# A change to a kernel

A Trainium2 kernel in raw Bass. Each change is traced through the code before it is run; then its result is given, and at the end why.

## The inputs

From the reference program:

~~~python
D_MODEL = 1024
BATCH = 1
SEQ = 256
DEPTH = 2
D_MIX = D_MODEL
HG_HEADS = 4
HG_DK = 128
HG_DV = 128
HG_W = HG_HEADS * HG_DV
HG_CHUNK = 64
NSA_HEADS = 8
NSA_KV_HEADS = 2
NSA_DH = 64
NSA_G = NSA_HEADS // NSA_KV_HEADS
NSA_W = NSA_HEADS * NSA_DH
KV_W = NSA_KV_HEADS * NSA_DH
CMP_BLOCK = 32
CMP_STRIDE = 16
CMP_HIDDEN = 128
SLC_BLOCK = 64
SLC_TOPK = 16
SLC_Q_BLOCK = 64
WINDOW = 512
Q_BLOCK = 128
FORCE_SCORE = 1e4
ROPE_THETA = 500000.0
ROPE_DIM = NSA_DH // 4
PLE_DIM = 256
RMS_EPS = 1e-6
IN_SPLITS = (HG_W,) * 5 + (NSA_W,) + (KV_W,) * 6 + (3 * NSA_HEADS, NSA_W)
IN_COLS = 5 * HG_W + NSA_W + 6 * KV_W + 3 * NSA_HEADS + NSA_W
N_EVEN = (DEPTH + 1) // 2
N_ODD = DEPTH // 2
LRU_WIDTH = D_MODEL // 2
LRU_HEADS = 8
LRU_HEAD_DIM = LRU_WIDTH // LRU_HEADS
LRU_CONV = 4
LRU_C = 8.0
LRU_MIN_RAD = 0.9
LRU_MAX_RAD = 0.999
SC_WIDTH = D_MODEL // 2
SC_CONV = 3
EVEN_IN = 2 * LRU_WIDTH + 3 * SC_WIDTH
SGU_WIDTH = D_MODEL // 2
SGU_HEADS = 8
CHUNK = 128
FOX_HEADS = 8
def setup_inputs(seed=0):
    out = dict(first_inputs(seed))
    for name, value in second_inputs(seed + 1).items():
        if name != "x":
            out[name + "_2"] = value
    return out
def setup_inputs(seed=0):
    import zlib
    import numpy as np
    out = dict(_drawn_inputs(seed))
    spreads = {}
    factors = {'hgrn_onorm_g': 4.602,
     'nsa_qnorm_g': 8.0,
     'nsa_knorm_g': 8.0,
     'cmp_pe': 4.902,
     'ple_norm_g': 5.378,
     'lru_ba_2': 8.0,
     'lru_bx_2': 5.257,
     'sgu_norm_2': 5.59,
     'fox_bf_2': 4.945,
     'sgu_b_2': 2.892}
    for name, (base, spread) in spreads.items():
        noise = np.random.default_rng([zlib.crc32(name.encode()), seed]).standard_normal(out[name].shape)
        drawn = base * np.exp(spread * noise) if base else spread * noise
        out[name] = __import__('jax').numpy.asarray(drawn.astype(out[name].dtype))
    for name, factor in factors.items():
        out[name] = (out[name] * factor).astype(out[name].dtype)
    return out
~~~

## The kernel

This version passes the check below. Parts that the changes do not touch are left out, as marked.

~~~python
from contextlib import ExitStack
import numpy as np
import concourse.bass as bass
from concourse import mybir
P = 128
T = 256
NT = T // P
D = 1024
ND = D // P
DEPTH = 2
HALF = 512
NH4 = HALF // P
# ... lines 13 to 21 left out
SLOTS = 3
PANEL = 2048
# ... lines 24 to 61 left out
    at = 0
# ... lines 63 to 117 left out
    def put(key, src, c0, n, split=True):
# ... lines 119 to 134 left out
LOADS, LOAD_NO, SPLIT_NO = panel_plan()
LANDED = []
# ... lines 137 to 140 left out
def build(nc, a, out):
    fills = {}
    bank_fills = [0] * 8
    with ExitStack() as ctx:
        def sb(name, cols, dt=F32):
            return ctx.enter_context(nc.sbuf_tensor(name, [P, cols], dt))
        sems = {}
        def sem(name):
            if name not in sems:
                sems[name] = ctx.enter_context(nc.semaphore(name))
            return sems[name]
        PS = ctx.enter_context(nc.psum_tensor("ps", [P, 4096], F32))
        ps = [PS[:, 512 * b:512 * (b + 1)] for b in range(8)]
        psum_full = [sem(f"psum_full{b}") for b in range(8)]
        psum_free = [sem(f"psum_free{b}") for b in range(8)]
        panel_landed = [sem(f"panel_landed{s}") for s in range(SLOTS)]
# ... lines 157 to 161 left out
        def v3(t, n, off=0):
            w = t.shape[1] - off
            return t[:, off:off + w].rearrange("p (n w) -> p n w", n=n)
        H = sb("residual", ND * T)
        XP = sb("input_parts", 2 * ND * T, F32R)
        XH, XL = XP[:, 0:ND * T], XP[:, ND * T:2 * ND * T]
        SQ = sb("squares", ND * T)
        RAW = sb("panels", SLOTS * PANEL)
        HI, LO = sb("panels_high", SLOTS * PANEL, F32R), sb("panels_low", SLOTS * PANEL, F32R)
# ... lines 171 to 185 left out
        AD = sb("decay_diag", 1024)
# ... lines 187 to 205 left out
        U0L = nc.alloc_sbuf_tensor_at("first_unscaled_low", [P, ND * T], F32R, offset=first_low_at)
        SC = sb("cmp_scores", 256)
        SS = sb("small", 256)
        PCT = sb("cmp_probs_t", 256)
        VCB = sb("cmp_values", 512)
        HID = sb("cmp_hidden", 64)
        HIDV = sb("cmp_hidden_rep", P)
        KC = sb("cmp_k", 64)
        KCZ = sb("cmp_k_padded", 64)
# ... lines 215 to 220 stand in the diff
        raw, high_slots, low_slots = ([t[:, s * PANEL:(s + 1) * PANEL] for s in range(SLOTS)] for t in (RAW, HI, LO))
        def const(name):
            at, n = CONST_COLS[name]
            return CN[:, at:at + n]
        def vec(name, n=0, m=1):
            at = VEC_AT[name] + n
            return VC[:, at:at + m]
        h3, xf3, sq3, xh3, xl3 = (v3(t, ND) for t in (H, XF, SQ, XH, XL))
        x_parts = XP[:, :].rearrange("p (s c t) -> p s c t", s=2, c=ND)
        ident = const("ident")
# ... lines 231 to 233 left out
        ad = AD[:, :].rearrange("p (h n t) -> p h n t", h=4, n=NT)
        ac = v3(AC, 4)
        vh = v3(VH, NT)
# ... lines 237 to 243 left out
        at = 0
# ... lines 245 to 252 left out
        vrows = v3(QN, 8)
        FINAL, OUT, TS = UK[:, :], KZ, SS[:, 0:8]
        def panel_size(n):
            name, l, *r = LOADS[n][0]
            return {"vv0": NKH * VV, "vv1": NKH * VV, "ff": ND * 8}.get(name, PANEL)
# ... lines 258 to 260 left out
        def free(name):
            return psum_free[fills[name][0]]
# ... lines 263 to 265 left out
        def bank(name):
            return ps[fills[name][0]]
# ... lines 268 to 294 left out
        sq_ready, sq_folded = sem("squares_ready"), sem("squares_folded")
# ... lines 296 to 314 left out
        cmp_shift_ready, cmp_exp_ready, cp_ready = (sem("cmp_shifted_ready"), sem("cmp_exp_ready"),
                                                    sem("cmp_probs_ready"))
        nmax_ready = sem("neg_max_ready")
        exps_ready = sem("exps_ready")
        p_ready = sem("probs_ready")
        sig_ready, gate_tanh_ready = sem("gate_sigmoids_ready"), sem("gate_tanh_ready")
# ... lines 321 to 326 stand in the diff
        down_done, half_done = sem("ffn_down_done"), sem("half_by_token_done")
        out_stored = sem("out_stored")
        gain_landed, token_out = sem("final_gain_landed"), sem("out_by_token_ready")
        token_squares, token_squares_added = sem("out_squares_ready"), sem("out_squares_added")
        token_rinv = sem("out_rinv_ready")
        dve_step, act_step = sem("vector_step"), sem("scalar_step")
        BF = sb("forget_bias", 1)
        glu = [v3(t, 4) for t in (SG, HZ)]
        ones, head_ones = const("ones"), const("head_ones")
# ... lines 336 to 339 left out
        unscaled_no = {n: i for i, n in enumerate(gains)}
# ... lines 341 to 345 left out
        ul, uh = ([U[:, (s * ND + c) * T:(s * ND + c + 1) * T] for c in range(ND)] for s in range(2))
        sums = [v3(t, 4) for t in (KQ, FG)]
# ... lines 348 to 350 left out
        GH, GL = sb("ffn_hidden_high", 1024, F32R), sb("ffn_hidden_low", 1024, F32R)
        first_uh = [(GH, GL)[c // 4][:, (c % 4) * T:(c % 4 + 1) * T] for c in range(ND)]
        first_ul = [U0L[:, c * T:(c + 1) * T] for c in range(ND)]
        hidden = [v3(VH[:, par * 512:(par + 1) * 512], 2) for par in range(2)]
        gh3, gl3 = ([v3(t[:, par * 512:(par + 1) * 512], 2) for par in range(2)] for t in (GH, GL))
        block = ctx.enter_context(nc.Block())
        @block.tensor
        def _(pe):
# ... lines 359 to 366 left out
            def done(name, ins):
                order_of[name] = len(order_of)
                ins.then_inc(psum_full[fills[name][0]], 1)
                last_done[0] = name
# ... lines 371 to 386 left out
            def landed(key):
                n = LOAD_NO[key]
                pe.wait_ge(panel_landed[n % SLOTS], LANDED[n])
            def split(key):
                pe.wait_ge(low_ready, SPLIT_NO[key] + 1)
            def raw_panel(key, nk=ND, n=512):
                return raw[LOAD_NO[key] % SLOTS][:, 0:nk * n].rearrange("p (k n) -> p k n", k=nk)
# ... lines 394 to 409 left out
            def small_chunk(dst, w3, col, x3, nk=ND, m=P):
                for k in range(nk):
                    ins = pe.matmul(dst, w3[:, k, col:col + m], x3[:, k, :], start=(k == 0), stop=(k == nk - 1))
                return ins
# ... lines 414 to 428 left out
            def first_two(names, b, keys, nidx, sum_bank=0, sum_at=None):
                x = [(uh[k], ul[k]) if nidx in gains else (xh3[:, k, :], xl3[:, k, :]) for k in range(ND)]
                for i in range(2):
# ... lines 432 to 445 left out
                    if names:
                        done(names[i], ins)
# ... lines 448 to 450 left out
            def tokens(names, b, keys, cols=HALF, between=None, normed=False):
                for n in range(NT):
                    begin(names[n], b + n)
                for h, key in enumerate(keys):
# ... lines 455 to 457 left out
                    for n in range(NT):
                        ins = by_token(ps[b + n][:, 0:cols], parts(key, NKH, cols), n, h)
                        if h == 1:
                            done(names[n], ins)
# ... lines 462 to 469 left out
            def norm_sum(nidx, b=0, quarters=range(4)):
                for g in quarters:
                    if g == 0:
                        begin(f"ms{nidx}", b)
                    pe.wait_ge(sq_ready, 4 * nidx + g + 1)
                    for c in (2 * g, 2 * g + 1):
                        ins = pe.matmul(ps[b][:, 0:T], ones, sq3[:, c, :], start=(c == 0), stop=(c == ND - 1))
                    if g == 3:
                        done(f"ms{nidx}", ins)
# ... lines 479 to 487 stand in the diff
            pe.wait_ge(ident_landed, 16)
            pe.wait_ge(gain_rows_landed, 16)
            begin("gain", 5)
            done("gain", pe.transpose(ps[5][:, 0:16], vrows[0:16, 0, :], ident[0:16, 0:16]))
            for h in range(2):
                pe.wait_ge(x_landed[h], 16)
                for g in (2 * h, 2 * h + 1):
                    b = (0, 3, 4, 7)[g]
                    begin(f"x{g}", b)
                    for j in range(4):
                        c, n = 2 * g + j // 2, j % 2
                        ins = pe.transpose(ps[b][:, j * P:(j + 1) * P], xt[:, n, c * P:(c + 1) * P], ident)
                    done(f"x{g}", ins)
            def turn_vectors():
# ... lines 502 to 504 left out
                for g in range((NVT + 3) // 4):
                    b = (0, 7)[g]
                    begin(f"vec{g}", b)
                    for j in range(min(4, NVT - 4 * g)):
                        r = min(P, NVEC - (4 * g + j) * P)
                        ins = pe.transpose(ps[b][:, j * P:j * P + r], vrows[0:r, 4 * g + j, :], ident[0:r, 0:r])
                    done(f"vec{g}", ins)
            def first_four():
                for i, (name, key) in enumerate((f"{w}{g}", (f"{w}{g}", 0)) for w in ("hf", "hq") for g in range(2)):
# ... lines 514 to 517 left out
                    for k in range(ND):
# ... lines 519 to 530 left out
                    done(f"{name}_0", ins)
# ... lines 532 to 534 left out
            def scores(tag, u, q, keys, forget=None):
# ... lines 536 to 544 left out
                for r in range(2):
                    diagonal = ps[b[r]][:, 0:512].rearrange("p (n s) -> p n s", n=2)[:, :, 0:P]
                    ins = pe.matmul(diagonal, IDB[:, :], NGB[:, :].unsqueeze(1).to_broadcast([P, 2, P]),
                                    start=False, stop=True, skip_group_check=True)
                    if forget is None:
                        done(f"{tag}S{r}_{u}", ins)
                if forget is not None:
# ... lines 552 to 558 stand in the diff
                bb = pidx % 2
                pe.wait_ge(p_ready, pidx + 1)
                begin(f"{tag}A{u}", 6)
                for r in range(2):
                    pe.transpose(ps[6][:, r * T:r * T + P], probs[bb][0][:, r, :], ident)
                    ins = pe.transpose(ps[6][:, r * T + P:(r + 1) * T], probs[bb][1][:, r, 0:P], ident)
                done(f"{tag}A{u}", ins)
                begin(f"{tag}B{u}", 7)
                for r in range(2):
                    ins = pe.transpose(ps[7][:, r * P:(r + 1) * P], probs[bb][1][:, r, P:T], ident)
                done(f"{tag}B{u}", ins)
            def values(tag, u, pidx, vals, o, start, close=None):
# ... lines 571 to 578 left out
                if close:
                    done(close, ins)
            def output(tag, l):
                for g in range(4):
# ... lines 583 to 585 left out
                    for ks in (range(0, 4), range(4, ND)):
                        for j in range(2):
                            for k in ks:
                                if g == 0:
                                    pe.wait_ge(y_ready, 4 * l + k // 2 + 1)
                                ins = product3(ps[b][:, j * T:(j + 1) * T],
                                               [t[:, k, j * P:(j + 1) * P] for t in parts(key)],
                                               tuple(t[:, k * T:(k + 1) * T] for t in ((GH, GL) if k < 4 else (XH, XL))),
                                               k == 0 and j == 0, True, skip_group_check=True)
                    done(f"{tag}{g}", ins)
# ... lines 596 to 599 left out
            for l in range(DEPTH):
# ... lines 601 to 870 left out
                for g in range(4):
# ... lines 872 to 875 left out
                    for j in range(2):
                        ins = small_chunk(ps[b][:, j * T:(j + 1) * T], raw_panel(("pp", l), 2, 1024),
                                          (2 * g + j) * P, ptr[:, l], nk=2)
                    done(f"pp{g}_{l}", ins)
# ... lines 880 to 885 left out
            for l in range(DEPTH):
                L = DEPTH + l
                todo = noting(L)
                if l == 0:
                    def panels(*names):
                        for name, b in names:
                            for g in range(2):
                                two_chunks(f"{name}{g}", b + g, (f"{name}{g}", L),
                                           normed=nidx if (name, g) == ("ga", 0) else None)
                    first_two(["xa0", "xa1"], (1, 2), [("xa0", L), ("xa1", L)], nidx, 0, (0, 7))
                    panels(("ga", 5))
                    pe.wait_ge(bd_landed, 64)
                    for name, w, b in (("lr", 0, (7, 0)), ("li", 512, (1, 2))):
                        for g in range(2):
# ... lines 900 to 905 left out
                            done(f"{name}{g}", ins)
                    panels(("cp", 3), ("vb", 5), ("bp", 1))
                    normed_last[nidx] = "bp1"
                else:
                    first_two(["fq0", "fq1"], (1, 2), [("fq0", L), ("fq1", L)], nidx, 0, (1, 2))
                    for g in range(2):
# ... lines 912 to 918 stand in the diff
                    pe.wait_ge(sgu_landed, 16)
                    for g in range(2):
                        begin(f"wt{g}", (7, 2)[g])
                        for j in range(4):
                            hd = 4 * g + j
                            ins = pe.transpose(ps[(7, 2)[g]][:, j * P:(j + 1) * P],
                                               PT[:, hd * P:(hd + 1) * P], ident)
                        done(f"wt{g}", ins)
                    todo(("wt",))
                    for g in range(2):
# ... lines 929 to 940 stand in the diff
                        begin(f"sg{g}", b)
                        for j in range(2):
                            for n in range(NT):
                                for r in range(2):
                                    hd = 4 * g + 2 * j + r
                                    s = j * T + n * P
                                    ins = pe.matmul(ps[b][64 * r:64 * r + 64, s:s + P],
                                                    QN[:, n * 512 + hd * 64:n * 512 + (hd + 1) * 64],
                                                    AD[:, hd * P:(hd + 1) * P], start=True, stop=True)
                        done(f"sg{g}", ins)
# ... lines 951 to 963 left out
                    def output_rows(g, ks):
                        key, b = (f"wo{g}", L), out_banks[g]
# ... lines 966 to 968 left out
                        for j in range(2):
                            for k in ks:
                                pe.wait_ge(y_ready, 4 * L + k // 2 + 1)
# ... lines 972 to 974 left out
                        if ks[-1] == ND - 1:
                            done(f"wm_{l}_{g}", ins)
# ... lines 977 to 1110 left out
        def _(act):
            steps = [0]
            def link(ins):
                steps[0] += 1
                ins.then_inc(act_step, 1)
                act.wait_ge(act_step, steps[0])
            def f(dst, src, func, **kw):
                return nc.scalar.activation(dst, src, func, **kw)
            def copy_out(name, dst, src):
                full(act, name)
                nc.scalar.copy(dst, src).then_inc(free(name), 1)
            def high_part(n, slot, size=PANEL, when=None, landed=None):
                if landed is None:
                    landed = LANDED[n]
                act.wait_ge(panel_landed[n % SLOTS], landed)
                if when is not None:
                    act.wait_ge(*when)
                nc.scalar.copy(high_slots[slot][:, 0:size], raw[n % SLOTS][:, 0:size]).then_inc(high_ready, 1)
# ... lines 1129 to 1142 left out
            def input_high(nidx, chunks=range(ND)):
                for c in chunks:
                    act.wait_ge(xf_ready, 8 * nidx + c + 1)
                    nc.scalar.copy(xh3[:, c, :], xf3[:, c, :]).then_inc(xh_ready, 1)
# ... lines 1147 to 1159 left out
            def square(g):
                f(sq3[:, 2 * g:2 * g + 2, :], h3[:, 2 * g:2 * g + 2, :], ACT.Square).then_inc(sq_ready, 1)
            def squares(nidx, ready, between=None, quarters=range(4)):
                if 3 in quarters and nidx not in gains:
                    log_exp()
                for g in quarters:
# ... lines 1166 to 1168 left out
                    f(sq3[:, 2 * g:2 * g + 2, :], h3[:, 2 * g:2 * g + 2, :], ACT.Square).then_inc(sq_ready, 1)
# ... lines 1170 to 1173 left out
            def norm(nidx):
                full(act, f"ms{nidx}")
                f(RINV[:, :], bank(f"ms{nidx}")[:, 0:T], ACT.Ln, bias=EPSC[:, 0:1],
                  scale=1.0 / D).then_inc(free(f"ms{nidx}"), 1)
                drained(act, f"ms{nidx}")
# ... lines 1179 to 1181 left out
            def head_rinv(names, dst, width, n):
                for j, name in enumerate(names):
                    full(act, name)
                    w = n // len(names)
                    f(dst[:, j * w:(j + 1) * w], bank(name)[:, 0:w], ACT.Ln, bias=EPSC[:, 0:1],
                      scale=1.0 / width).then_inc(free(name), 1)
                drained(act, names[-1])
                return f(dst, dst, ACT.Exp, scale=-0.5)
            def exps(tag, u, pidx):
# ... lines 1191 to 1194 left out
                for r in range(2):
# ... lines 1196 to 1200 left out
                    ins.then_inc(free(name), 1)
# ... lines 1202 to 1214 left out
            for g in range(4):
# ... lines 1216 to 1219 left out
                if g == 0:
                    act.wait_ge(half_landed, 16)
                    nc.scalar.copy(high_slots[0][:, 0:PANEL // 2], raw[0][:, 0:PANEL // 2]).then_inc(half_high, 1)
                if g == 2:
                    act.wait_ge(panel_landed[0], 16)
                    nc.scalar.copy(high_slots[0][:, PANEL // 2:], raw[0][:, PANEL // 2:]).then_inc(high_ready, 1)
                    high_from[0] = -1
                    next_high[0] = 1
            def first_squares(g):
                drained(act, f"x{g}")
                f(sq3[:, 2 * g:2 * g + 2, :], h3[:, 2 * g:2 * g + 2, :], ACT.Square).then_inc(sq_ready, 1)
# ... lines 1231 to 1242 left out
            f(RINV[:, :], bank("ms0")[:, 0:T], ACT.Ln, bias=EPSC[:, 0:1], scale=1.0 / D).then_inc(free("ms0"), 1)
# ... lines 1244 to 1250 left out
            for l in range(DEPTH):
# ... lines 1252 to 1284 left out
                for place, step, *arg in agenda[l]:
# ... lines 1286 to 1295 left out
                    elif step == "copy":
                        name, dst = f"{arg[0]}_{l}", dest[arg[0]]
                        copy_out(name, dst, bank(name)[:, 0:dst.shape[1]])
                        if arg[0] == "nq1":
                            drained(act, name)
                            f(SQ[:, 0:1024], QN[:, :], ACT.Square).then_inc(qsq_ready, 1)
                    elif step == "blocks":
# ... lines 1303 to 1309 left out
                        ins.then_inc(free(name), 1)
# ... lines 1311 to 1315 left out
                    elif step == "gates":
                        for n in range(NT):
# ... lines 1318 to 1320 left out
                            f(gates[:, n, :], bank(name)[:, 2 * P:VV], ACT.Exp, scale=-1.0).then_inc(free(name), 1)
# ... lines 1322 to 1330 left out
                    elif step == "k_pad":
# ... lines 1332 to 1338 left out
                        ins.then_inc(free(name), 1)
# ... lines 1340 to 1352 left out
                    elif step == "o_square":
# ... lines 1354 to 1356 left out
                        f(SQ[:, 0:1024], QP[:, :], ACT.Square).then_inc(osq_ready, 1)
# ... lines 1358 to 1362 left out
                    elif step == "cmp_softmax":
                        act.wait_ge(cmp_shift_ready, l + 1)
                        f(SC[:, :], SC[:, :], ACT.Exp).then_inc(cmp_exp_ready, 1)
# ... lines 1366 to 1396 left out
                for g in range(4):
# ... lines 1398 to 1400 left out
                    f(Y[:, s], bank(name)[:, :], ACT.Sigmoid).then_inc(free(name), 1)
# ... lines 1402 to 1406 left out
            for l in range(DEPTH):
                if l == 0:
# ... lines 1409 to 1423 left out
                    for g in range(2):
                        full(act, f"ga{g}")
                        f(SG[:, g * 512:(g + 1) * 512], bank(f"ga{g}")[:, :],
                          ACT.Gelu_apprx_tanh).then_inc(free(f"ga{g}"), 1)
                        split_after(f"ga{g}")
                    for name, dst, bias in (("lr", HZ, "lru_ba_2"), ("li", NZ, "lru_bx_2")):
                        for g in range(2):
# ... lines 1431 to 1435 left out
                            ins.then_inc(free(f"{name}{g}"), 1)
# ... lines 1437 to 1465 left out
                else:
# ... lines 1467 to 1478 left out
                    for g in range(2):
# ... lines 1480 to 1482 left out
                        nc.scalar.copy(kz[64:128, g, 1, :, :], src[64:128]).then_inc(free(f"fk{g}"), 1)
# ... lines 1484 to 1488 left out
                    for place, step, *arg in agenda[DEPTH + l]:
# ... lines 1490 to 1493 left out
                        elif step == "zg":
                            for n in range(NT):
                                full(act, f"zg{n}")
                                f(QN[:, n * 512:(n + 1) * 512], bank(f"zg{n}")[:, :],
                                  ACT.Gelu_apprx_tanh).then_inc(free(f"zg{n}"), 1)
# ... lines 1499 to 1512 left out
                        elif step == "zu":
                            g = arg[0]
                            full(act, f"zu{g}")
                            f(SG[:, g * 512:(g + 1) * 512], bank(f"zu{g}")[:, :],
                              ACT.Gelu_apprx_tanh).then_inc(free(f"zu{g}"), 1)
# ... lines 1518 to 1564 left out
                def last_round(i):
# ... lines 1566 to 1574 left out
                    taps(0, i, 1, v3(ps[2], 2)).then_inc(taps_ready, 1)
# ... lines 1576 to 1613 left out
        def _(dve):
            steps = [0]
            V = nc.vector
            def step(ins):
                steps[0] += 1
                ins.then_inc(dve_step, 1)
            def settle():
                dve.wait_ge(dve_step, steps[0])
            def link(ins):
                step(ins)
                settle()
            def wide(col, shape):
                return col.to_broadcast(shape)
            def normed(nidx, gain, g0):
# ... lines 1628 to 1630 left out
                def chunk_low(c):
                    dve.wait_ge(xh_ready, 8 * nidx + c + 1)
                    V.tensor_tensor(xl3[:, c, :], xf3[:, c, :], xh3[:, c, :].bitcast(F32),
                                    ALU.subtract).then_inc(xn_ready, 1)
# ... lines 1635 to 1641 left out
            def unscaled_low(nidx, g):
                for c in (2 * g, 2 * g + 1):
                    dve.wait_ge(uh_ready, 8 * unscaled_no[nidx] + c + 1)
                    V.scalar_tensor_tensor(ul[c], h3[:, c, :], vec(gains[nidx][0], gains[nidx][1] + c),
                                           uh[c].bitcast(F32), ALU.mult, ALU.subtract).then_inc(u_ready, 1)
# ... lines 1647 to 1652 left out
            def scale_out(name, dst, factor=None):
                full(dve, name)
                scaled(dst, bank(name)[:, :], factor).then_inc(free(name), 1)
            def mixed_low(m, i):
# ... lines 1657 to 1659 left out
                V.tensor_tensor(low[:, s], Y[:, s], high[:, s].bitcast(F32), ALU.subtract).then_inc(y_ready, 1)
            def low_part(n, slot, count, size=PANEL):
                dve.wait_ge(high_ready, count)
                V.tensor_tensor(low_slots[slot][:, 0:size], raw[n % SLOTS][:, 0:size], high_slots[slot][:, 0:size].bitcast(F32),
                                ALU.subtract).then_inc(low_ready, 1)
            next_low = [0]
            def split_low(place, most=len(SPLIT_KEYS)):
                while next_low[0] < most and next_low[0] in high_from and high_from[next_low[0]] <= place:
                    q = next_low[0]
                    n = LOAD_NO[SPLIT_KEYS[q]]
                    low_part(n, q % SLOTS, q + 1, panel_size(n))
# ... lines 1671 to 1683 left out
            def normalise(tag, u, pidx, gate=None):
# ... lines 1685 to 1692 left out
                for n in range(NT):
                    w = (n + 1) * P
                    ins = V.tensor_tensor(probs[bb][n], probs[bb][n],
                                          s4[:, 2 * n:2 * n + 2].unsqueeze(2).to_broadcast([P, 2, w]), ALU.mult)
                ins.then_inc(p_ready, 1)
            def fold(nidx, g):
# ... lines 1699 to 1708 stand in the diff
                V.tensor_tensor(H[:, s], H[:, s], bank(name)[:, :], ALU.add).then_inc(free(name), 1)
            def add_odd_output(nidx):
                add_quarter("wm_1_0", 0)
                split_after("wm_1_0")
                unscaled_low(nidx, 0)
                add_quarter("wm_1_1", 1)
# ... lines 1715 to 1753 left out
            def first_unscaled_low(g):
                dve.wait_ge(uh_ready, 2 * g + 2)
                for c in (2 * g, 2 * g + 1):
                    V.scalar_tensor_tensor(first_ul[c], bank(f"x{g}")[:, (c % 2) * T:(c % 2 + 1) * T], vec("norm_g", c),
                                           first_uh[c].bitcast(F32), ALU.mult, ALU.subtract).then_inc(u_ready, 1)
            def residual_out(g):
                V.tensor_copy(H[:, g * 512:(g + 1) * 512], bank(f"x{g}")[:, :]).then_inc(free(f"x{g}"), 1)
            first_unscaled_low(0)
            dve.wait_ge(half_high, 1)
            V.tensor_tensor(low_slots[0][:, 0:PANEL // 2], raw[0][:, 0:PANEL // 2],
                            high_slots[0][:, 0:PANEL // 2].bitcast(F32), ALU.subtract).then_inc(half_low, 1)
# ... lines 1765 to 1767 left out
            V.tensor_tensor(low_slots[0][:, PANEL // 2:], raw[0][:, PANEL // 2:],
                            high_slots[0][:, PANEL // 2:].bitcast(F32), ALU.subtract).then_inc(low_ready, 1)
# ... lines 1770 to 1802 left out
            for h, name in enumerate(("hf1_0", "hq0_0")):
# ... lines 1804 to 1807 left out
                for c in chunks:
                    dve.wait_ge(xh_ready, c + 1)
                    V.tensor_tensor(xl3[:, c, :], xf3[:, c, :], xh3[:, c, :].bitcast(F32),
                                    ALU.subtract).then_inc(xn_ready, 1)
# ... lines 1812 to 1831 left out
            for l in range(DEPTH):
# ... lines 1833 to 1851 left out
                def level(n, g):
# ... lines 1853 to 1864 left out
                    elif n == NBLK_LVL:
# ... lines 1866 to 1869 left out
                        ins.then_inc(free(name), 1)
# ... lines 1871 to 1896 left out
                for place, kind, *arg in agenda[l]:
# ... lines 1898 to 1942 left out
                    elif kind == "hidden":
# ... lines 1944 to 1946 left out
                        V.tensor_tensor(HID[:, :], bank(f"hid_{l}")[:, 0:64], SS[:, 0:64],
                                        ALU.mult).then_inc(free(f"hid_{l}"), 1)
                        drained(dve, f"hid_{l}")
                        V.tensor_copy(HIDV[:, :].rearrange("p (g r c) -> p g r c", g=2, r=4),
                                      HID[:, 32:64].rearrange("p (g c) -> p g c", g=2).unsqueeze(2)
                                      .to_broadcast([P, 2, 4, 16])).then_inc(hidden_ready, 1)
                    elif kind == "cmp_kv":
                        full(dve, f"vc_{l}")
                        V.tensor_tensor(v3(VCB, 8), const("head16").unsqueeze(2).to_broadcast([P, 8, 64]),
                                        bank(f"vc_{l}")[:, 0:64].unsqueeze(1).to_broadcast([P, 8, 64]),
                                        ALU.mult).then_inc(free(f"vc_{l}"), 1)
# ... lines 1958 to 1970 left out
                    elif kind == "cmp_softmax":
# ... lines 1972 to 1979 left out
                        V.tensor_tensor(s4, by_tile("cmp_neg"),
                                        bank(name)[:, 0:256].rearrange("p (n h c) -> p n h c", n=NT, h=8),
                                        ALU.add).then_inc(free(name), 1)
                        drained(dve, name)
                        link(V.tensor_reduce(r2, s3, AX_X, ALU.max))
                        V.tensor_tensor(s3, s3, r2.unsqueeze(2).to_broadcast([P, 16, 16]),
                                        ALU.subtract).then_inc(cmp_shift_ready, 1)
# ... lines 1987 to 2001 left out
                    elif kind == "on_half":
                        name = f"on0_{l}"
                        full(dve, name)
                        V.scalar_tensor_tensor(Y[:, 1024:1536], bank(name)[:, :], 0.5, NZ[:, 0:512],
                                               ALU.mult, ALU.mult).then_inc(free(name), 1)
# ... lines 2007 to 2023 left out
                    elif kind == "on":
                        name = f"on1_{l}"
                        full(dve, name)
                        V.scalar_tensor_tensor(Y[:, 1536:2048], bank(name)[:, :], 0.5, NZ[:, 512:1024],
                                               ALU.mult, ALU.mult).then_inc(free(name), 1)
# ... lines 2029 to 2043 left out
                for g in range(4):
# ... lines 2045 to 2048 left out
                    V.tensor_tensor(H[:, s], H[:, s], Y[:, s], ALU.add).then_inc(h_ready, 1)
# ... lines 2050 to 2058 left out
            for l in range(DEPTH):
                if l == 0:
# ... lines 2061 to 2093 left out
                    for c in range(4):
                        s = slice(c * T, (c + 1) * T)
                        step(V.tensor_tensor_scan(UW[:, 1024 + c * T:1024 + (c + 1) * T], QN[:, s], QR[:, s], 0.0,
                                                  ALU.mult, ALU.add))
# ... lines 2098 to 2100 left out
                    settle()
                    for g in range(2):
                        s = slice(g * 512, (g + 1) * 512)
                        V.tensor_tensor(Y[:, s], UW[:, 1024 + g * 512:1024 + (g + 1) * 512], SG[:, s],
# ... lines 2105 to 2108 left out
                    for g in range(2):
                        drained(dve, f"cp{g}")
                        full(dve, f"vb{g}")
                        V.tensor_tensor(QP[:, g * 512:(g + 1) * 512], bank(f"vb{g}")[:, :],
                                        KQ[:, g * 512:(g + 1) * 512], ALU.mult).then_inc(free(f"vb{g}"), 1)
# ... lines 2114 to 2117 left out
                    for g in range(2):
                        dve.wait_ge(conv_ready, 3 + g)
                        step(taps(None, g, lambda j: QP[:, (2 * g + j) * T:(2 * g + j + 1) * T], AD,
                                  "sconv_w_2", 3))
                    settle()
                    for g in range(2):
                        full(dve, f"bp{g}")
                        V.tensor_tensor(Y[:, 1024 + g * 512:1024 + (g + 1) * 512], bank(f"bp{g}")[:, :],
                                        AD[:, g * 512:(g + 1) * 512], ALU.mult).then_inc(free(f"bp{g}"), 1)
# ... lines 2127 to 2129 left out
                        mixed_low(DEPTH, i)
                    split_after("bp1")
                else:
                    split_after("down3_0")
                    normed(nidx, "mix1_norm_2", 0)
                    for name in ("fq0", "fq1", "fk0", "fk1"):
# ... lines 2136 to 2145 stand in the diff
                    link(V.tensor_scalar(SC[0:8, :], SC[0:8, :], 0.0, None, ALU.min))
                    dve.wait_ge(act_part, 5)
# ... lines 2148 to 2157 stand in the diff
                            row_max("f", arg[0], 8 * DEPTH + arg[0])
                        elif kind == "normalise":
                            normalise("f", arg[0], 8 * DEPTH + arg[0])
                        elif kind == "zg":
                            dve.wait_ge(act_part, 6)
                            V.tensor_reduce(NT16[:, :], NZ[:, :].rearrange("p (q d) -> p q d", d=64), AX_X,
                                            ALU.add).then_inc(dve_part, 1)
                        elif kind == "zg_norm":
                            dve.wait_ge(act_part, 7)
                            V.tensor_tensor(QN[:, :].rearrange("p (q d) -> p q d", d=64),
                                            QN[:, :].rearrange("p (q d) -> p q d", d=64),
                                            NT16[:, :].unsqueeze(2).to_broadcast([P, 16, 64]),
                                            ALU.mult).then_inc(sgu_ready, 1)
                        elif kind == "wt":
                            for g in range(2):
                                full(dve, f"wt{g}")
                                V.tensor_tensor(AD[:, g * 512:(g + 1) * 512].rearrange("p (j t) -> p j t", j=4),
                                                v3(bank(f"wt{g}"), 4),
                                                const("upper").unsqueeze(1).to_broadcast([P, 4, P]),
                                                ALU.mult).then_inc(free(f"wt{g}"), 1)
                        elif kind in ("sg0", "sg1"):
# ... lines 2179 to 2182 left out
                            for j in range(2):
                                c = 2 * g + j
                                ins = V.scalar_tensor_tensor(
                                    v3(HZ, 4)[:, c, :].rearrange("p (n t) -> p n t", n=NT),
                                    bank(kind)[:, j * T:(j + 1) * T].rearrange("p (n t) -> p n t", n=NT),
                                    vec("sgu_norm_2", c), v3(AC, 4)[:, c:c + 1, :].to_broadcast([P, NT, P]),
                                    ALU.mult, ALU.add)
                            ins.then_inc(free(kind), 1)
# ... lines 2191 to 2199 left out
                        elif kind == "fo":
                            g = arg[0]
                            full(dve, f"fo{g}")
                            V.tensor_copy(Y[:, 1024 + g * 512:1024 + (g + 1) * 512],
                                          bank(f"fo{g}")[:, :]).then_inc(free(f"fo{g}"), 1)
# ... lines 2205 to 2219 left out
                def add_half(par, i, half):
                    dve.wait_ge(half_out, 4 * i + (2 * par + half - 1 + N_HALVES * l))
                    s = sums[par][:, 2 * half:2 * half + 2, :]
                    V.tensor_tensor(s, s, up_halves[half][:, :, 1, :], ALU.add).then_inc(psum_free[2 * half], 1)
# ... lines 2224 to 2241 left out
                def hidden_low(par, i):
# ... lines 2243 to 2248 left out
                    V.tensor_tensor(gl3[par], hidden[par], gh3[par].bitcast(F32), ALU.subtract).then_inc(act_ready, 1)
# ... lines 2250 to 2264 left out
                def last_round(i):
# ... lines 2266 to 2280 left out
                    tap(0, i, 1, 1, 2, v3(ps[2], 2)).then_inc(psum_free[2], 1)
# ... lines 2282 to 2286 left out
                    V.tensor_tensor(gl3[0], hidden[0], gh3[0].bitcast(F32), ALU.subtract).then_inc(act_ready, 1)
# ... lines 2288 to 2297 left out
            for n in range(NT):
                b = fills[f"res{n}0"][0]
                dve.wait_ge(token_squares, n + 1)
                V.tensor_tensor(TS[:, 4 + n:5 + n], TS[:, 2 * n:2 * n + 1], TS[:, 2 * n + 1:2 * n + 2],
                                ALU.add).then_inc(token_squares_added, 1)
# ... lines 2303 to 2313 left out
        def _(sp):
# ... lines 2315 to 2321 left out
            def load_panel(n):
# ... lines 2323 to 2339 left out
                for c, m in parts:
                    sp.dma_start(dst[:, :, at:at + m],
                                 w[:, c:c + m].rearrange("(k p) n -> p k n", p=P)).then_inc(panel_landed[n % SLOTS], 16)
# ... lines 2343 to 2345 left out
            for h in range(2):
                sp.dma_start(xt[:, :, HALF * h:HALF * (h + 1)], xsrc[:, :, HALF * h:HALF * (h + 1)]).then_inc(x_landed[h], 16)
                c0 = LOADS[0][2]
                sp.dma_start(v3(RAW, SLOTS * ND)[:, NKH * h:NKH * (h + 1), :],
                             first[:, NKH * h:NKH * (h + 1), c0:c0 + T]).then_inc((half_landed, panel_landed[0])[h], 16)
# ... lines 2351 to 2360 left out
            sp.dma_start(BF[0:8, 0:1], a["fox_bf_2"].rearrange("a h -> h a")).then_inc(bias_landed, 16)
            def ffn(l):
                n0, q0 = LOAD_NO[("gate", l, 0)], SPLIT_NO[("gate", l, 0)]
                def round_loads(par, i):
                    for kind in range(3):
# ... lines 2366 to 2374 left out
                        sp.dma_start(dst, src).then_inc(panel_landed[n % SLOTS], 16)
# ... lines 2376 to 2381 left out
            for n, (key, *_) in enumerate(LOADS):
# ... lines 2383 to 2398 left out
                if name == "fk0":
                    sp.dma_start(FINAL, a["final_norm_2"].unsqueeze(0).to_broadcast([P, D])).then_inc(gain_landed, 16)
                    sp.dma_start(PT[:, 0:1024].rearrange("p (h s) -> p h s", h=8),
                                 a["sgu_w_2"][0].rearrange("h t s -> t h s")).then_inc(sgu_landed, 16)
                    for h in range(8):
                        r, c = h % 2, h // 2
                        sp.dma_start(AC[64 * r:64 * r + 64, c * P:(c + 1) * P],
                                     a["sgu_b_2"][0, h:h + 1, :].to_broadcast([64, P])).then_inc(bt_landed, 16)
# ... lines 2407 to 2429 left out
~~~

## The check

Each version is built for the chip and then run in the instruction-level simulator with its race detector on. The run must end, and the outputs must be finite and agree with the reference within bounds. A version can fail by a data race, a semaphore race, a deadlock, NaN or inf, wrong values, a read of memory that it has not written, or a refusal by the build. The simulator fills memory that was never written with NaN and refuses most reads of bytes that still belong to an earlier tile. The race detector takes semaphore waits and drains, with what follows from them, as order. Queue order serves between TensorE's matmuls and transposes, except in the row-tile case below; on another engine it does not order a compute instruction's write after an earlier compute instruction's read, whatever the distance. It also counts as data races, when nothing orders them, two engines on one PSUM bank and 32-partition quadrant, reads included; two matmuls from different row tiles of one tiling mode into one bank and quadrant; and two Pool instructions in which different Q7 cores both read or both write the same 16 partitions, the cores being counted from each operand's start partition. A wait on an engine's compute instruction covers its earlier compute instructions. Most reads of SBUF or PSUM bytes last written under another tensor's name are refused, padding included.

## Change 1, to the kernel above

~~~diff
--- before.py
+++ after.py
@@ -215,6 +215,10 @@
         NM = sb("neg_max", 8)
         SM = sb("prob_sums", 8)
         PP = FK
+        FP = VCB[:, 0:T]
+        FWT = sb("forget_weights", ND * 40, F32R)
+        FW = FWT[:, :].rearrange("p (k n) -> p k n", k=ND)
+        ONR = sb("ones_rounded", P, F32R)
         HP = NZ[:, 0:256]
         ZR = sb("zeros", P)
         NT16 = sb("head_stats", 16)
@@ -321,6 +325,7 @@
         conv_ready = sem("conv_first_tap_ready")
         act_part = sem("scalar_part_ready")
         dve_part = sem("vector_part_ready")
+        forget_weights_ready = sem("forget_weights_ready")
         forget_ready, sgu_ready, y_ready = sem("forget_ready"), sem("sgu_ready"), sem("mixed_ready")
         taps_ready, first_back_done = sem("ffn_first_taps_ready"), sem("ffn_second_taps_done")
         silu_ready, act_ready = sem("ffn_silu_ready"), sem("ffn_hidden_ready")
@@ -479,9 +484,7 @@
             def folded_sum(nidx, b=0):
                 begin(f"ms{nidx}", b)
                 pe.wait_ge(sq_folded, nidx + 1)
-                for c in range(2):
-                    ins = pe.matmul(ps[b][:, 0:T], ones, sq3[:, c, :], start=(c == 0), stop=(c == 1))
-                done(f"ms{nidx}", ins)
+                done(f"ms{nidx}", pe.matmul(ps[b][:, 0:T], ones, sq3[:, 0, :], start=True, stop=True))
             def product(name, b, n, lhs, rhs):
                 begin(name, b)
                 done(name, pe.matmul(ps[b][:, 0:n], lhs, rhs, start=True, stop=True))
@@ -552,7 +555,7 @@
                     for r in range(2):
                         for n in range(NT):
                             w, c = (n + 1) * P, n * P
-                            ins = pe.matmul(ps[b[r]][:, c:c + w], ones[0:8, :], forget[:, r, 0:w],
+                            ins = pe.matmul(ps[b[r]][:, c:c + w], ONR[0:40, :], forget[:, r, 0:w],
                                             start=False, stop=True, skip_group_check=True)
                         done(f"{tag}S{r}_{u}", ins)
             def turn(tag, u, pidx):
@@ -912,7 +915,11 @@
                         two_chunks(f"fk{g}", 3 + g, (f"fk{g}", L), normed=nidx if g == 0 else None)
                     landed(("ff", L))
                     begin("fl", 7)
-                    done("fl", small_chunk(ps[7][0:8, 0:T], raw_panel(("ff", L), ND, 8), 0, xf3, m=8))
+                    pe.wait_ge(forget_weights_ready, 1)
+                    for k in range(ND):
+                        ins = pe.matmul(ps[7][0:40, :].rearrange("p (s t) -> p s t", s=2), FW[:, k, :], x_parts[:, :, k, :],
+                                        start=(k == 0), stop=(k == ND - 1))
+                    done("fl", ins)
                     release(("ff", L))
                     tokens(["zg0", "zg1"], 0, [("zg0", L), ("zg1", L)])
                     todo(("zg",))
@@ -929,12 +936,12 @@
                         two_chunks(f"zu{g}", 5 + g, (f"zu{g}", L))
                         todo(("zu", g))
                     todo(("zg_norm",))
-                    pe.wait_ge(forget_ready, 1)
+                    pe.wait_ge(forget_ready, 2)
                     drained(pe, "fq1")
                     drained(pe, "fk1")
                     def unit(u):
                         scores("f", u, QR[:, u * T:(u + 1) * T], kz[:, u // 2, :, u % 2, :],
-                               UW[0:8, :].rearrange("p (h t) -> p h t", h=8)[:, 2 * u:2 * u + 2, :])
+                               v3((GH, GL)[u // 2], 4)[0:40, 2 * (u % 2):2 * (u % 2) + 2, :])
                         todo(("scores", u))
                     def mix_tokens(g):
                         b = 6 + g
@@ -1699,10 +1706,10 @@
                 dve.wait_ge(sq_ready, 4 * nidx + g + 1)
                 settle()
                 ins = V.tensor_tensor(SQ[:, 0:512], SQ[:, 0:512], SQ[:, g * 512:(g + 1) * 512], ALU.add)
+                step(ins)
                 if g == 3:
-                    ins.then_inc(sq_folded, 1)
-                else:
-                    step(ins)
+                    settle()
+                    V.tensor_tensor(SQ[:, 0:T], SQ[:, 0:T], SQ[:, T:2 * T], ALU.add).then_inc(sq_folded, 1)
             def add_quarter(name, g):
                 full(dve, name)
                 s = slice(g * 512, (g + 1) * 512)
@@ -2136,10 +2143,22 @@
                         if name[:2] == "fq":
                             scale_out(name, QR[:, int(name[2]) * 512:(int(name[2]) + 1) * 512], 0.125)
                         split_after(name)
+                        if name == "fq1":
+                            n = LOAD_NO[("ff", DEPTH + l)]
+                            src = raw[n % SLOTS][:, 0:ND * 8].rearrange("p (k n) -> p k n", k=ND)
+                            step(V.tensor_scalar(FWT[:, :], AD[:, 0:ND * 40], 0.0, None, ALU.mult))
+                            dve.wait_ge(panel_landed[n % SLOTS], LANDED[n])
+                            settle()
+                            link(V.tensor_copy(FW[:, :, 0:8], src))
+                            V.tensor_tensor(FW[:, :, 32:40], src, FW[:, :, 0:8].bitcast(F32),
+                                            ALU.subtract).then_inc(forget_weights_ready, 1)
+                    step(V.memset(FP[0:40, :], 0.0))
+                    step(V.tensor_copy(ONR[0:40, :], ones[0:40, :]))
                     dve.wait_ge(bias_landed, 16)
                     full(dve, "fl")
-                    V.tensor_scalar(SC[0:8, :], bank("fl")[0:8, 0:T], BF[0:8, 0:1], None,
-                                    ALU.add).then_inc(free("fl"), 1)
+                    link(V.tensor_scalar(SC[0:8, :], bank("fl")[0:8, 0:T], BF[0:8, 0:1], None, ALU.add))
+                    link(V.tensor_tensor(SC[0:8, :], SC[0:8, :], bank("fl")[0:8, T:2 * T], ALU.add))
+                    V.tensor_tensor(SC[0:8, :], SC[0:8, :], bank("fl")[32:40, 0:T], ALU.add).then_inc(free("fl"), 1)
                     drained(dve, "fl")
                     V.scalar_tensor_tensor(SS[0:8, :], SC[0:8, :], -1.0, SC[0:8, :], ALU.mult,
                                            ALU.min).then_inc(dve_part, 1)
@@ -2148,10 +2167,12 @@
                     link(V.tensor_tensor(SC[0:8, :], SS[0:8, :], SC[0:8, :], ALU.subtract))
                     link(V.tensor_tensor_scan(PCT[0:8, :], ones[0:8, 0:1].to_broadcast([8, T]), SC[0:8, :], 0.0,
                                               ALU.mult, ALU.add))
-                    V.tensor_tensor(UW[0:8, :].rearrange("p (h t) -> p h t", h=8),
-                                    PCT[0:8, :].unsqueeze(1).to_broadcast([8, 8, T]),
-                                    ident[0:8, 0:8].unsqueeze(2).to_broadcast([8, 8, T]),
-                                    ALU.mult).then_inc(forget_ready, 1)
+                    link(V.tensor_copy(FP[0:8, :].bitcast(F32R), PCT[0:8, :]))
+                    link(V.tensor_tensor(FP[32:40, :], PCT[0:8, :], FP[0:8, :], ALU.subtract))
+                    for i, t in enumerate((GH, GL)):
+                        V.tensor_tensor(v3(t, 4)[0:40], FP[0:40, :].unsqueeze(1).to_broadcast([40, 4, T]),
+                                        const("sum_of_four")[0:40, 4 * i:4 * i + 4].unsqueeze(2).to_broadcast([40, 4, T]),
+                                        ALU.mult).then_inc(forget_ready, 1)
                     split_after("fl")
                     for place, kind, *arg in agenda[DEPTH + l]:
                         if kind == "scores":
~~~

### Trace

1. The hunks in order.
- Hunk 1: `FP` is a view `VCB[:, 0:T]`; new tensors `FWT` (320 columns, `F32R`, viewed as `FW` [128, 8, 40]) and `ONR` (128 columns, `F32R`).
- Hunk 2: new semaphore `forget_weights_ready`.
- Hunk 3: `folded_sum` issues one matmul on `sq3[:, 0, :]`.
- Hunk 4: the forget matmul uses `ONR[0:40, :]` with K = 40.
- Hunk 5: `fl` becomes eight matmuls into `ps[7][0:40, :]` from `FW` and `x_parts`.
- Hunk 6: the `forget_ready` wait becomes 2; the forget operand moves from `UW` to `GH`/`GL`.
- Hunk 7: `fold` adds `SQ[:, T:2 * T]` into `SQ[:, 0:T]` at g = 3.
- Hunk 8: VectorE fills `FWT`, `FP`, `ONR`, and sums three PSUM pieces into `SC[0:8]`.
- Hunk 9: VectorE splits `PCT[0:8]` into `FP[0:8]` and `FP[32:40]`, then writes `GH`, `GL` on partitions 0 to 39.

2. Fold. Is the new add ordered after the quarter add? At g = 3 `step(ins)` raises `steps[0]`, `settle()` waits for it, and the half add then reads `SQ[:, 0:512]`. `sq_folded` still rises once per `nidx`, matching `pe.wait_ge(sq_folded, nidx + 1)`. `sq3[:, 0, :]` is `SQ[:, 0:256]`, which then holds all eight chunks. Count and order are both kept.

3. Space. The growth is (320 + 128) × 4 = 1792 bytes a partition. The total cannot be formed, and the offset `first_low_at` is computed in lines left out.

4. Filling `FWT`. The zeroing reads `AD[:, 0:320]` times 0.0, so a NaN there would survive. In the l = 0 branch `taps(None, g, ..., AD, "sconv_w_2", 3)` writes `AD` on VectorE, `settle()` follows, and `AD[:, g * 512:(g + 1) * 512]` is read for g = 0, 1. The bytes are finite and written under `AD`. The zeroing is stepped, and `settle()` precedes the copy into `FW[:, :, 0:8]`. That copy is linked before the subtract reads it, and the panel is awaited with `LANDED[n]`. TensorE waits `forget_weights_ready` ≥ 1, which covers all three instructions.

5. Can that wait deadlock? VectorE waits for the `ff` panel after `fq1` and before `split_after("fk0")`. With three slots, load n needs the slot of load n − 3 free. Whether that slot depends on a later VectorE split is decided by `panel_plan` and `load_panel`, both left out. The reload of the slot follows `release(("ff", L))` on TensorE, which comes after the `forget_weights_ready` wait, so VectorE's reads of `raw` precede it.

6. The `fl` matmuls. For k = 0 to 7 the stationary operand is [128, 40] and the moving operand [128, 2, 256], so the output is 512 fp32 columns, exactly bank 7, partitions 0 to 39. `start` is set at k = 0 only. Rows 0 to 7 hold high weights times XH (columns 0 to 255) and times XL (256 to 511); rows 32 to 39 hold low weights times XH. The three pieces read by VectorE are these, and only low × low is dropped. Both operands are `F32R`. `XH`/`XL` were consumed by `two_chunks` for `fk0` with `normed=nidx` earlier on TensorE; its waits are left out.

7. Summing on VectorE. Each add has one SBUF input and one PSUM input, so `bank("fl")[32:40, 0:T]` beside `SC[0:8]` is not a pair of SBUF inputs. The first two are linked; the third carries `free("fl")` once, and `drained(dve, "fl")` precedes the next read of `SC`. The increment count is unchanged.

8. `FP` and `ONR` before use. The memset of `FP[0:40]` and the copy into `ONR[0:40]` are stepped, and the first `link` after `full(dve, "fl")` settles both. `VCB` was last used in the first DEPTH loop, and VectorE has since waited on later TensorE banks. `FP` is read only by VectorE, under the name `cmp_values`. Rows 8 to 31 stay zero.

9. The subtract `V.tensor_tensor(FP[32:40, :], PCT[0:8, :], FP[0:8, :], ALU.subtract)`. Do the two SBUF inputs start apart? Both start at partition 0; only the output starts at 32. The Trainium skill, "VectorE: DVE Perf Modes", states that the hang and the refusal NCC_IBIR297 concern the start partitions of the SBUF inputs, and its held rule treats a moved output quadrant as an ordinary case. In the final products `FP[0:40]` and the constant both start at 0. Neither condition is met.

10. Dtypes. `FP[0:8, :].bitcast(F32R)` is written as `F32R` inside an fp32 tensor and then read as fp32 by VectorE. The matmul operands `GH`, `GL`, `ONR`, `FWT` are `F32R` tensors written by engine instructions with an `F32R` output. On a rounded write through a bitcast view the Trainium skill does not say; it remains a small build risk.

11. The selector. The forget term for head h is the sum over 40 rows of `FP[p, t]` × `sum_of_four[p, h]`. It is right if row p selects head p for p < 8 and row 32 + h selects head h. The name fits four stacked identities, which in 32-row form give `[p % 32 == j]` and meet both conditions. The constant's definition is left out, and no hunk adds it, so it must already be in `CONST_COLS`. Index check: u = 0 gives `GH` slots 0:2, heads 0, 1; u = 1 gives `GH` 2:4, heads 2, 3; u = 3 gives `GL` 2:4, heads 6, 7, matching `4 * i:4 * i + 4`.

12. Writing `GH`/`GL`: does an earlier reader remain? The previous readers are TensorE's FFN matmuls of l = 0 through `gh3`/`gl3`. VectorE has passed `full(dve, "fl")`, an increment on a later matmul. The Trainium skill, "PSUM — Partial Sum Buffer", states that matmuls start and complete in program order, and the check takes that wait as covering earlier ones. VectorE's own earlier reads of `gh3` are covered by the intervening links. `forget_ready` rises twice and TensorE waits for 2.

13. Do later writers overrun the forget reads? `output` reads `(GH, GL)` as the high and low parts of mixed chunks k < 4, so `mixed_low` and its ScalarE partner write there. In the odd layer chunks 0 to 3 are the SGU half, produced after `sg0`/`sg1`. If those parts go to `GH`/`GL` while `unit(u)` still reads them, the write would race with or precede the scores. The odd layer uses its own `output_rows`, whose operand lines 972 to 974 are left out, as are `mixed_low`'s choice of buffer and the order of `mix_tokens` against `unit`. No printed line writes `GH`/`GL` between `forget_ready` and the last `unit`.

14. Row tiles. The forget matmul grows from K = 8 to K = 40, still starting at partition 0. The Trainium skill, "PSUM — Partial Sum Buffer", warns only of different row tiles of one mode in one bank; all of these sit at row 0, with `start=False` onto columns already written by the scores.

15. Weighing. No printed line gives a certain fault. The open points, by likelihood: reuse of `GH`/`GL` in the odd layer (step 13), the content of `sum_of_four` (step 11), the panel wait (step 5), the bitcast and space (steps 10, 3). The riskiest new access is the VectorE write of `GH`/`GL`, closed backwards by `full(dve, "fl")` and forwards by `pe.wait_ge(forget_ready, 2)`. The forecast is a pass.

Verdict before the run: it passes the check (chance of passing: 62 in 100).

### Result

The version failed with a data race.

~~~text
PsumBankConflict: PSUM bank conflict (core 0): PE WRITE(ps) and the earlier PE WRITE(ps) both use PSUM bank 3, partitions 0-31, and nothing orders them: the earlier instruction is PE instruction #5533 and engine PE is only synchronized with PE instructions through #5433. PSUM collision: two Tensor Engine matmuls from different row tiles (stationary operands at SBUF partitions 64 and 0, tiling mode 64x128) write the same PSUM bank quadrant (partitions 0-127 and 0-127) without ordering. The PE array runs different row tiles of one tiling mode concurrently; on trn2 this is NRT error 1004 (PSUM_COLLISION) at 4 or more fp32 columns per matmul and silently wrong sums at 1-2 columns.
Prior Instruction I-5672 :  PE Matmult out=[dt.float32@ps_set+1664:[[4096, 128], [1, 256]]] in=[dt.float32@k_padded_set+131584:[[2048, 64], [1, 256]], dt.float32@q_rope_set+65664:[[1024, 64], [1, 128]]] start_tensor_calc=False stop_tensor_calc=True tile_size=(64, 128) tile_position=(64, 0) 
Current Instruction I-5677 :  PE Matmult out=[dt.float32@ps_set+1536:[[4096, 128], [1, 128]]] in=[dt.float32r@ffn_hidden_high_set+256:[[1024, 40], [1, 128]], dt.float32r@ones_rounded_set:[[128, 40], [1, 128]]] start_tensor_calc=False stop_tensor_calc=True tile_size=(64, 128) tile_position=(0, 0) 
~~~

## Trying a fix

The message pairs a score matmul with a forget matmul in bank 3. The earlier one contracts 64 partitions from 64 (`k_padded`, `q_rope`), tile (64, 0), columns 128 to 383. The later one multiplies `ONR[0:40, :]` by `GH` slot 1 into columns 0 to 127. Forty rows round up to a 64-row tile at (0, 0): the same mode, another row tile, so queue order does not serve. The former `ones[0:8, :]` fitted a 32-row tile. Step 14 looked only at the start partition. The line with `ONR[0:40, :]` set it off. The matmul can leave the 64-row mode. Two pieces at partitions 0 and 32 would again be two row tiles of one mode, so contracting all 128 partitions, with zeros in the added rows, suits. No other printed matmul contracts 40.

~~~diff
--- before.py
+++ after.py
@@ -556,5 +556,5 @@
                         for n in range(NT):
                             w, c = (n + 1) * P, n * P
-                            ins = pe.matmul(ps[b[r]][:, c:c + w], ONR[0:40, :], forget[:, r, 0:w],
+                            ins = pe.matmul(ps[b[r]][:, c:c + w], ONR[:, :], forget[:, r, 0:w],
                                             start=False, stop=True, skip_group_check=True)
                         done(f"{tag}S{r}_{u}", ins)
@@ -942,5 +942,5 @@
                     def unit(u):
                         scores("f", u, QR[:, u * T:(u + 1) * T], kz[:, u // 2, :, u % 2, :],
-                               v3((GH, GL)[u // 2], 4)[0:40, 2 * (u % 2):2 * (u % 2) + 2, :])
+                               v3((GH, GL)[u // 2], 4)[:, 2 * (u % 2):2 * (u % 2) + 2, :])
                         todo(("scores", u))
                     def mix_tokens(g):
@@ -2153,6 +2153,6 @@
                             V.tensor_tensor(FW[:, :, 32:40], src, FW[:, :, 0:8].bitcast(F32),
                                             ALU.subtract).then_inc(forget_weights_ready, 1)
-                    step(V.memset(FP[0:40, :], 0.0))
-                    step(V.tensor_copy(ONR[0:40, :], ones[0:40, :]))
+                    step(V.memset(FP, 0.0))
+                    step(V.tensor_copy(ONR[:, :], ones))
                     dve.wait_ge(bias_landed, 16)
                     full(dve, "fl")
@@ -2171,6 +2171,6 @@
                     link(V.tensor_tensor(FP[32:40, :], PCT[0:8, :], FP[0:8, :], ALU.subtract))
                     for i, t in enumerate((GH, GL)):
-                        V.tensor_tensor(v3(t, 4)[0:40], FP[0:40, :].unsqueeze(1).to_broadcast([40, 4, T]),
-                                        const("sum_of_four")[0:40, 4 * i:4 * i + 4].unsqueeze(2).to_broadcast([40, 4, T]),
+                        V.tensor_tensor(v3(t, 4), FP.unsqueeze(1).to_broadcast([P, 4, T]),
+                                        const("sum_of_four")[:, 4 * i:4 * i + 4].unsqueeze(2).to_broadcast([P, 4, T]),
                                         ALU.mult).then_inc(forget_ready, 1)
                     split_after("fl")
~~~

The forget matmul now takes a full 128-row tile, like the `IDB` matmul that already writes these banks after the scores, so the two no longer share a tiling mode. Rows 40 to 127 of `FP` are zero and add nothing, provided `sum_of_four` is finite there, which is likely. No count or space total changes. The new rows lie in columns already written. A later writer of `GH` or `GL`, or wrong selector values, may still show. Chance of passing: 80 in 100.

The patched version passed the check.

The pass bears out the cause and raises no second fault. The patch cures the fault: the forget sum leaves the 64-row mode, with zeros in the added rows and no added wait. It gives up none of the change, but the split products and `ONR` now fill all 128 partitions. The pass does not show which of the four hunks were each needed, and the patched version was not run on a chip. No other printed place needs mending.

## Why change 1 failed

The rule is that matmuls from different row tiles of one tiling mode must not write one PSUM bank and quadrant unordered; it stands in the check, in the message and in the page that step 14 cites. Before the change the 8-row operand likely took a smaller mode than the 64-row score tile, which kept the pair apart.

The trace in hindsight. Step 14 went wrong at "all of these sit at row 0": it gave the score matmuls the forget matmul's start partition, and noted 8 rows becoming 40 without asking which tile 40 rows take. The score matmul lines are left out, but the printed code hinted at a 64-row tile at partition 64: `kz[64:128, g, 1, :, :]` is filled apart, and `scores` loops `r in range(2)` over banks `b[r]`. That was enough to keep the question open. Step 15 did not list it and called the VectorE write of `GH`/`GL` the riskiest new access. The open points of steps 3, 5, 10, 11 and 13 were no faults for the check: the patched version keeps the tensor sizes, the panel wait, the bitcast, `sum_of_four` and the use of `GH`/`GL`. It also keeps the zeroing from `AD`, so step 4's reading of finite bytes there held.

To carry over. When a change alters the partition count or the start partition of a matmul whose PSUM bank and quadrant other matmuls also write, accumulating or not, work out its new row tile and tiling mode. Then look for other matmuls into that bank and quadrant that have the same mode and another row tile, with nothing but queue order between them.
